# A change to a kernel

A Trainium2 kernel in Tile. Each change is traced through the code before it is run; then its result is given, and at the end why.

## The inputs

From the reference program:

~~~python
D_MODEL = 2048
BATCH = 1
SEQ = 256
DEPTH = 2
N_A_LAYERS = DEPTH // 2
N_B_LAYERS = DEPTH - N_A_LAYERS
CONV_WIDTH = 31
N_HEADS = 16
HEAD_DIM = D_MODEL // N_HEADS
D_FF = -(-(8 * D_MODEL) // (3 * 256)) * 256
BRANCHES = ((128, 1), (512, 4), (2048, 16))
BLOCK = 128
RMS_EPS = 1e-6
LN_EPS = 1e-5
kernel_name = "yoco_conformer_dilated_alibi"
_drawn_inputs = setup_inputs
def setup_inputs(seed: int = 0) -> dict:
    key = jax.random.key(seed)
    ks = jax.random.split(key, 24)
    D, F, W = D_MODEL, D_FF, CONV_WIDTH
    def dense(k, shape, fan_in):
        return jax.random.normal(k, shape, jnp.float32) * (fan_in ** -0.5)
    def gain(k, shape):
        return 1.0 + 0.02 * jax.random.normal(k, shape, jnp.float32)
    def bias(k, shape):
        return 0.02 * jax.random.normal(k, shape, jnp.float32)
    return {
        "x": jax.random.normal(ks[0], (BATCH, SEQ, D), jnp.float32),
        "a_norm_g": gain(ks[1], (N_A_LAYERS, D)),
        "conv_w1": dense(ks[2], (N_A_LAYERS, D, 2 * D), D),
        "conv_b1": bias(ks[3], (N_A_LAYERS, 2 * D)),
        "conv_dw": dense(ks[4], (N_A_LAYERS, W, D), W),
        "conv_dw_b": bias(ks[5], (N_A_LAYERS, D)),
        "conv_ln_g": gain(ks[6], (N_A_LAYERS, D)),
        "conv_ln_b": bias(ks[7], (N_A_LAYERS, D)),
        "conv_w2": dense(ks[8], (N_A_LAYERS, D, D), D),
        "conv_b2": bias(ks[9], (N_A_LAYERS, D)),
        "kv_norm_g": gain(ks[10], (D,)),
        "w_k": dense(ks[11], (D, D), D),
        "w_v": dense(ks[12], (D, D), D),
        "b_norm_g": gain(ks[13], (N_B_LAYERS, D)),
        "w_q": dense(ks[14], (N_B_LAYERS, D, D), D),
        "w_o": dense(ks[15], (N_B_LAYERS, D, D), D),
        "ffn_norm_g": gain(ks[16], (DEPTH, D)),
        "ffn_w_gate": dense(ks[17], (DEPTH, D, F), D),
        "ffn_w_up": dense(ks[18], (DEPTH, D, F), D),
        "ffn_w_down": dense(ks[19], (DEPTH, F, D), F),
        "final_norm_g": gain(ks[20], (D,)),
    }
def setup_inputs(seed=0):
    import zlib
    import numpy as np
    out = dict(_drawn_inputs(seed))
    spreads = {}
    factors = {'a_norm_g': 3.868,
     'conv_b1': 3.753,
     'conv_ln_g': 3.528,
     'conv_ln_b': 4.124,
     'kv_norm_g': 7.289,
     'b_norm_g': 8.0,
     'ffn_norm_g': 3.105,
     'final_norm_g': 2.864}
    for name, (base, spread) in spreads.items():
        noise = np.random.default_rng([zlib.crc32(name.encode()), seed]).standard_normal(out[name].shape)
        drawn = base * np.exp(spread * noise) if base else spread * noise
        out[name] = __import__('jax').numpy.asarray(drawn.astype(out[name].dtype))
    for name, factor in factors.items():
        out[name] = (out[name] * factor).astype(out[name].dtype)
    return out
~~~

## The kernel

This version passes the check below.

~~~python
from contextlib import ExitStack, nullcontext
import numpy as np
import concourse.bass as bass
import concourse.tile as tile
from concourse import mybir
from concourse._compat import with_exitstack
F32 = mybir.dt.float32
F32R = mybir.dt.float32r
AF = mybir.ActivationFunctionType
ALU = mybir.AluOpType
AX = mybir.AxisListType
PSUM = bass.MemoryType.PSUM
P = 128
D = 2048
S = 256
DT = D // P
F = 5632
FT = F // P
NH = 16
TAPS = 31
PAD = TAPS - 1
RMS_EPS = 1e-6
LN_EPS = 1e-5
SCALE = P ** -0.5
SLOPES = [2.0 ** (-8.0 * (h + 1) / NH) for h in range(NH)]
BRANCHES = ((128, 1), (512, 4), (2048, 16))
GK, NB = 4, 256
GKV, NBV = 2, 512
RAW, AHEAD = 3, 2
NATIVE = 4
TAPS_OF = [(6, 0)] * 14 + [(6, 6), (3, 16)]
_VEC = {}
_NV = 0
for _n, _w in (("a_g", DT), ("b1", 2 * DT), ("dw", DT * TAPS), ("dw_b", DT), ("ln_g", DT), ("ln_b", DT),
               ("b2", DT), ("kv_g", DT), ("b_g", DT), ("f0_g", DT), ("f1_g", DT), ("eps", 2)):
    _VEC[_n] = _NV
    _NV += _w
C_ONES, C_ID, C_DIST, C_CNT = 0, P, 2 * P, 5 * P
_NC = 8 * P
def _constants():
    c = np.zeros((P, _NC), np.float32)
    c[:, C_ONES:C_ONES + P] = 1.0 / D
    c[:, C_ID:C_ID + P] = np.eye(P, dtype=np.float32)
    p = np.arange(P)[:, None]
    k = np.arange(P)[None, :]
    for i, (qo, ko) in enumerate(((0, 0), (P, 0), (P, P))):
        dist = (p + qo) - (k + ko)
        cnt = np.zeros((P, P), np.float32)
        for window, dil in BRANCHES:
            cnt += (dist >= 0) & (dist % dil == 0) & (dist <= window)
        c[:, C_DIST + i * P:C_DIST + (i + 1) * P] = np.where(cnt > 0, dist, 1e30)
        c[:, C_CNT + i * P:C_CNT + (i + 1) * P] = cnt
    return c
FIRST, LINE = 16512, 512
def _up(n, k):
    return -(-n // k) * k
def _bc(ap, n):
    return ap.unsqueeze(1).broadcast_to([ap.shape[0], n, ap.shape[1]])
@with_exitstack
def trunk(ctx: ExitStack, tc: tile.TileContext, xT, vec, const, w1, w2, wk, wv, wq, wo, wg0, wu0, wd0, wg1, wu1, wd1, fing, out):
    nc = tc.nc
    fp = ctx.enter_context(tc.tile_pool(name="fp", bufs=1))
    vecs = fp.tile([P, _NV], F32, name="vecs")
    small = {n: [fp.tile([P, 8], F32, name=f"{n}{i}") for i in range(k)] for n, k in (("table", 2), ("rstdn", 1), ("den", 3), ("m", 2), ("ss", 2))}
    turn = dict.fromkeys(small, 0)
    used_b = _up(4 * _NV, 32) + 32 * sum(map(len, small.values()))
    fp.tile([P, (_up(FIRST + used_b, LINE) - FIRST - used_b) // 4], F32, name="fill")
    def little(name, n):
        i = turn[name]
        turn[name] = (i + 1) % len(small[name])
        return small[name][i][:, 0:n]
    cp = ctx.enter_context(tc.tile_pool(name="cp", bufs=1))
    rp = ctx.enter_context(tc.tile_pool(name="rp", bufs=1))
    wp = ctx.enter_context(tc.tile_pool(name="wp", bufs=1))
    sp = ctx.enter_context(tc.tile_pool(name="sp", bufs=2))
    cst = cp.tile([P, _NC], F32, name="cst")
    nc.scalar.dma_start(vecs[:, 0:3 * DT], vec[:, 0:3 * DT])
    ones = cst[:, C_ONES:C_ONES + P]
    ident = cst[:, C_ID:C_ID + P]
    rms_eps, ln_eps = (vecs[:, _VEC["eps"] + i:_VEC["eps"] + i + 1] for i in range(2))
    distm = cst[:, C_DIST:C_DIST + 3 * P]
    cnt = cst[:, C_CNT:C_CNT + 3 * P]
    def v(name, i, n=1):
        o = _VEC[name] + i
        return vecs[:, o:o + n]
    hT = rp.tile([P, DT, S], F32, name="hT")
    def new_x(pool, name, n=DT):
        return pool.tile([P, n, 2, S], F32R, name=name)
    blocks = []
    def plan(w, u, kt_n, gk=GK):
        blocks.extend((w, u, g, gk) for g in range(kt_n // gk))
    TURNS = ((0, 0), (1, 0), (0, 1), (1, 1), (0, 2), (0, 3), (1, 2), (1, 3))
    blocks.extend((w1, u, g, GK) for u, g in TURNS)
    for u in range(2, DT):
        plan(w1, u, DT)
    for g in range(DT // GK):
        blocks.extend((w2, u, g, GK) for u in range(2))
    for u in range(2, DT // 2):
        plan(w2, u, DT)
    for wg, wu, wd in ((wg0, wu0, wd0), (wg1, wu1, wd1)):
        for u in range(FT // 2):
            plan(wg, u, DT)
            plan(wu, u, DT)
        if wd is wd1:
            for c in range(D // NBV):
                plan(wd, c, FT, GKV)
        else:
            for u in range(DT // 2):
                plan(wd, u, FT)
            for c in range(D // NBV):
                plan(wv, c, DT, GKV)
            for w in (wk, wq, wo):
                for u in range(DT // 2):
                    plan(w, u, DT)
    first_ff = next(i for i, b in enumerate(blocks) if b[0] is wg0)
    ready = []
    used = [0]
    conv_pool = []
    def emit_block():
        i = len(ready)
        w, u, g, gk = blocks[i]
        shape = [P, gk, GK * NB // gk]
        native = NATIVE if g == 0 and (w is w1 or w is w2 and u < 2) else 0
        by_dma = i > first_ff and i % 2 == 1
        lo = None
        if native:
            raw = conv_pool[0].tile(shape, F32, name="rawn", bufs=2)
        else:
            raw = wp.tile(shape, F32, name="raw", bufs=RAW)
        hi = None
        if native < gk:
            hi = wp.tile(shape, F32R, name="whi", bufs=AHEAD + 2)
            lo = wp.tile(shape, F32R, name="wlo", bufs=AHEAD + 2)
        src = w[u, g].rearrange("p (k n) -> p k n", k=gk)
        with_x = w is w1 and u == 0
        step = gk if not with_x else 1 if g == 0 else 2
        for s in range(0, gk, step):
            if with_x:
                load_x(GK * g + s, step)
            part = slice(s, s + step)
            nc.sync.dma_start(raw[:, part, :], src[:, part, :])
            part = slice(max(s, native), s + step)
            if part.start < part.stop:
                nc.scalar.copy(hi[:, part, :], raw[:, part, :])
                if by_dma:
                    nc.scalar.activation(lo, hi.bitcast(F32), AF.Copy, scale=-1.0)
                    nc.gpsimd.dma_start(lo, src, accum_op=ALU.add)
                    continue
                eng = nc.gpsimd if (w is w1 and u > 1) or (w is w2 and u < 2 and (u, g) in ((0, 1), (1, 1), (0, 2))) else nc.vector
                eng.tensor_tensor(out=lo[:, part, :], in0=raw[:, part, :], in1=hi[:, part, :].bitcast(F32), op=ALU.subtract)
        ready.append((raw, hi, lo))
        if with_x and g == DT // GK - 1:
            x_loaded()
    def next_block(w, u, g, ahead=AHEAD):
        i = used[0]
        used[0] += 1
        assert blocks[i][:3] == (w, u, g)
        while len(ready) < min(len(blocks), i + 1 + ahead + (i > first_ff and ahead > 0)):
            emit_block()
        return ready[i]
    queue = []
    def later(n, fn):
        queue.append([n, fn])
    def tick():
        for e in queue:
            e[0] -= 1
        for e in [e for e in queue if e[0] < 0]:
            queue.remove(e)
            e[1]()
    def flush():
        while queue:
            tick()
    one = ctx.enter_context(tc.tile_pool(name="one", bufs=1, space=PSUM))
    psum = []
    narrow_first = [False]
    def block(bk, x, hi, lo, tiles, kt_n):
        def wide():
            for kt, j, m, ws in tiles:
                nc.tensor.matmul(bk[:, m, :, :], hi[:, j, ws], x[:, kt, :, :], start=kt == 0, stop=kt == kt_n - 1 and m_last,
                                 skip_group_check=True)
        def narrow():
            for kt, j, m, ws in tiles:
                nc.tensor.matmul(bk[:, m, 0, :], lo[:, j, ws], x[:, kt, 0, :], start=False, stop=kt == kt_n - 1 and not m_last,
                                 skip_group_check=True)
        m_last = narrow_first[0] and tiles[0][0] > 0
        for fn in (narrow, wide) if m_last else (wide, narrow):
            fn()
        narrow_first[0] = not m_last
    def bank2():
        return psum[-1].tile([P, 2, 2, S], F32, name="pp", bufs=2)
    def aux(shape):
        return psum[-1].tile(shape, F32, name="aux", bufs=3 if len(psum) > 1 else 5)
    def project(w, u, kt_n, x):
        bk = bank2()
        for g in range(kt_n // GK):
            hi, lo = next_block(w, u, g)[1:]
            block(bk, x, hi, lo, [(g * GK + j, j, m, slice(m * P, (m + 1) * P)) for j in range(GK) for m in range(2)], kt_n)
            tick()
        return bk
    def project_mixed(w, units, x, xf):
        bks = [aux([P, 2, S]) if i else psum[-1].tile([P, 2, S], F32, name="pp", bufs=2) for i in range(len(units))]
        for u, g in TURNS if len(units) > 1 else [(0, g) for g in range(DT // GK)]:
            raw, hi, lo = next_block(w, units[u], g)
            for j in range(GK):
                kt = g * GK + j
                for m in range(2):
                    if kt < NATIVE:
                        passes = ((raw, xf[:, j, :]),)
                    else:
                        passes = ((hi, x[:, kt, 0, :]), (hi, x[:, kt, 1, :]), (lo, x[:, kt, 0, :]))
                    for i, (a, b) in enumerate(passes):
                        nc.tensor.matmul(bks[u][:, m, :], a[:, j, m * P:(m + 1) * P], b, start=kt == 0 and m == 0 and i == 0,
                                         stop=kt == DT - 1 and i == len(passes) - 1, skip_group_check=True)
            tick()
            if g == DT // GK - 1:
                yield bks[u]
    def project_pair(w, xf, x, bks):
        parts = [next_block(w, u, 0, 0)[0] for u in range(2)]
        for s in range(0, GK, 2):
            for bk, raw in zip(bks, parts):
                for kt in (s, s + 1):
                    for m in range(2):
                        nc.tensor.matmul(bk[:, m, 0, :], raw[:, kt, m * P:(m + 1) * P], xf[:, kt, :], start=kt == 0, stop=False,
                                         skip_group_check=True)
            yield
        for g in range(1, DT // GK):
            for u, bk in enumerate(bks):
                hi, lo = next_block(w, u, g, 0)[1:]
                tiles = [(g * GK + j, j, m, slice(m * P, (m + 1) * P)) for j in range(GK) for m in range(2)]
                for wide in ((True, False), (False, True))[u]:
                    for kt, j, m, ws in tiles:
                        if not wide:
                            nc.tensor.matmul(bk[:, m, 0, :], lo[:, j, ws], x[:, kt, 0, :], start=False, stop=False, skip_group_check=True)
                        else:
                            nc.tensor.matmul(bk[:, m, :, :], hi[:, j, ws], x[:, kt, :, :], start=False, stop=kt == DT - 1,
                                             skip_group_check=True)
                yield
    def project_nat(w, c, x, kt_n=DT, done=None):
        n = kt_n // GKV
        held = AHEAD + 1 if done else 0
        if done:
            outs = [aux([P, NBV]) for _ in range(2)]
        else:
            bk = bank2()
            outs = [bk[:, t, :, :].rearrange("p a b -> p (a b)") for t in range(2)]
        def tiles(hi, lo, g, j, t):
            kt = g * GKV + j
            o = outs[t]
            ts = slice(t * P, (t + 1) * P)
            nc.tensor.matmul(o, x[:, kt, 0, ts], hi[:, j, :], start=kt == 0, stop=False)
            nc.tensor.matmul(o, x[:, kt, 0, ts], lo[:, j, :], start=False, stop=False)
            nc.tensor.matmul(o, x[:, kt, 1, ts], hi[:, j, :], start=False, stop=kt == kt_n - 1)
        for g in range(n - held):
            hi, lo = next_block(w, c, g)[1:]
            for j in range(GKV):
                for t in range(2):
                    tiles(hi, lo, g, j, t)
            tick()
        last = []
        for t in range(2) if done else ():
            for g in range(n - held, n):
                if t == 0:
                    last.append(next_block(w, c, g)[1:])
                for j in range(GKV):
                    tiles(*last[g - n + held], g, j, t)
            done(t, outs[t])
        return outs
    def collect(bk, pool, name, bufs):
        t = pool.tile([P, 2, S], F32, name=name, bufs=bufs)
        nc.scalar.copy(t, bk[:, :, 1, :])
        nc.vector.tensor_tensor(out=t, in0=bk[:, :, 0, :], in1=t, op=ALU.add)
        return t
    def split_scaled(x, i, g):
        nc.scalar.activation(x[:, i, 0, :], hT[:, i, :], AF.Identity, scale=g)
        nc.vector.scalar_tensor_tensor(out=x[:, i, 1, :], in0=hT[:, i, :], scalar=g, in1=x[:, i, 0, :].bitcast(F32),
                                       op0=ALU.mult, op1=ALU.subtract)
    def table(func, ins):
        with tc.issue_after(ins):
            nc.scalar.activation(little("table", 1), ones[:, 0:1], func)
    class Norm:
        def __init__(self):
            self.acc = sp.tile([P, 2, S], F32, name="sqacc", bufs=2)
            self.n = 0
        def add(self, pair, square=nc.scalar, add=nc.gpsimd):
            sq = sp.tile([P, 2, S], F32, name="sq") if self.n else self.acc
            if square is nc.scalar:
                nc.scalar.activation(sq, pair, AF.Square)
            else:
                square.tensor_tensor(out=sq, in0=pair, in1=pair, op=ALU.mult)
            if self.n:
                add.tensor_tensor(out=self.acc, in0=self.acc, in1=sq, op=ALU.add)
            self.n += 1
        def rstd(self):
            st = aux([P, S])
            for i in range(2):
                nc.tensor.matmul(st, ones, self.acc[:, i, :], start=i == 0, stop=i == 1)
            r = sp.tile([P, S], F32, name="rstd")
            nc.scalar.activation(r, st, AF.Sqrt, bias=rms_eps)
            nc.vector.reciprocal(r, r)
            self.r = r
        def rstd_nat(self):
            st = aux([P, 2])
            for t in range(2):
                for i in range(2):
                    nc.tensor.matmul(st[:, t:t + 1], self.acc[:, i, t * P:(t + 1) * P], ones[:, 0:1], start=i == 0, stop=i == 1)
            r = little("rstdn", 2)
            nc.scalar.activation(r, st, AF.Sqrt, bias=rms_eps)
            nc.vector.reciprocal(r, r)
            self.rn = r
    def residual(bk, u, bias, norm):
        h2 = hT[:, 2 * u:2 * u + 2, :]
        if bias is None:
            nc.vector.tensor_tensor(out=h2, in0=bk[:, :, 0, :], in1=h2, op=ALU.add)
        else:
            for i in range(2):
                nc.vector.scalar_tensor_tensor(out=h2[:, i, :], in0=bk[:, i, 0, :], scalar=v(bias, 2 * u + i), in1=h2[:, i, :],
                                               op0=ALU.add, op1=ALU.add)
        nc.vector.tensor_tensor(out=h2, in0=bk[:, :, 1, :], in1=h2, op=ALU.add)
        norm.add(h2)
    def out_proj(w, kt_n, x, bias, g, first=()):
        nx = new_x(rp, "x")
        norm = Norm()
        for u in range(DT // 2):
            residual(first[u] if u < len(first) else project(w, u, kt_n, x), u, bias, norm)
            for i in (2 * u, 2 * u + 1):
                split_scaled(nx, i, v(g, i))
        return nx, norm
    x = new_x(rp, "x")
    norm = Norm()
    with tc.tile_pool(name="cv", bufs=1) as cv, tc.tile_pool(name="cvu", bufs=1) as cvu:
        conv_psum = ExitStack()
        psum.append(conv_psum.enter_context(tc.tile_pool(name="psc", bufs=1, space=PSUM)))
        conv_pool.append(cv)
        cT = cv.tile([P, DT, S], F32, name="cT")
        xf = cv.tile([P, NATIVE, S], F32, name="xf")
        diag = cv.tile([P, sum(n for _, n in TAPS_OF), P], F32, name="diag", tag="z")
        up = cvu.tile([P, DT, PAD + S], F32, name="up")
        nc.gpsimd.memset(up[:, :, 0:PAD], 0.0)
        warm = little("table", 1)
        nc.scalar.activation(warm, up[:, 0, 0:1], AF.Identity)
        def load_x(kt, n):
            nc.sync.dma_start(hT[:, kt:kt + n, :], xT[:, kt:kt + n, :])
            for j in range(kt, kt + n):
                if j < NATIVE:
                    nc.vector.tensor_scalar(out=xf[:, j, :], in0=hT[:, j, :], scalar1=v("a_g", j), scalar2=None, op0=ALU.mult)
                else:
                    split_scaled(x, j, v("a_g", j))
        def x_loaded():
            nc.sync.dma_start(cst, const)
            nc.sync.dma_start(vecs[:, 3 * DT:], vec[:, 3 * DT:])
            for j in range(0, DT, 2):
                norm.add(hT[:, j:j + 2, :], *((nc.gpsimd, nc.gpsimd) if j < 4 else (nc.scalar, nc.vector)))
        shift = None
        def glu(bk, j):
            nc.vector.tensor_tensor(out=bk, in0=bk, in1=_bc(norm.r, 2), op=ALU.mult)
            gate = cv.tile([P, S], F32, name="gate", bufs=2)
            sigmoid = nc.scalar.activation(gate, bk[:, 0, :], AF.Sigmoid, bias=v("b1", DT + j))
            nc.vector.scalar_tensor_tensor(out=up[:, j, PAD:], in0=bk[:, 1, :], scalar=v("b1", j), in1=gate, op0=ALU.add, op1=ALU.mult)
            return sigmoid.ins
        on_diag = [(j, k) for j in range(DT) for k in range(TAPS_OF[j][1])]
        n_diag = len(on_diag)
        def set_diag(i):
            j, k = on_diag[i]
            nc.scalar.activation(diag[:, i, :], ident, AF.Copy, scale=v("dw", j * TAPS + k))
        def conv(j):
            n_pool, n_pe = TAPS_OF[j]
            n_vec = TAPS - n_pool - n_pe
            acc = [aux([P, S]) for _ in range(3 if j == DT - 1 else 2)]
            pe_acc = acc[-1]
            begun = n_pe > 0 and j < DT - 1
            parts = []
            leaves = 0
            def tap(k):
                return up[:, j, k:k + S], v("dw", j * TAPS + k)
            def on_pe():
                for k in range(n_pe):
                    nc.tensor.matmul(pe_acc, diag[:, on_diag.index((j, k)), :], tap(k)[0], start=k == 0, stop=k == n_pe - 1)
            def on_vector(k, i):
                win, w = tap(k)
                if i < 2 and not (i and begun):
                    nc.scalar.activation(acc[i], win, AF.Copy, scale=w)
                else:
                    nc.vector.scalar_tensor_tensor(out=acc[i % 2], in0=win, scalar=w, in1=acc[i % 2], op0=ALU.mult, op1=ALU.add)
            def products(lo, hi):
                for k in range(lo, hi):
                    if k % 4 == 0:
                        parts.append(cv.tile([P, 4, S], F32, name="prod", bufs=3))
                    dst = parts[-1][:, k % 4, :]
                    if k == n_pool:
                        nc.scalar.activation(dst, shift, AF.Copy, scale=-1.0)
                    else:
                        win, w = tap(TAPS - n_pool + k)
                        if k == 0:
                            i = nc.scalar.activation(dst, win, AF.Identity, scale=w, bias=v("dw_b", j))
                        else:
                            i = nc.scalar.activation(dst, win, AF.Copy, scale=w)
                        last_product[:] = [i.ins]
            def step(n):
                if n == 0:
                    nonlocal leaves
                    leaves = n_pool + (shift is not None)
                if n == 0 and n_pe:
                    on_pe()
                vector = [i for i in range(n_vec) if i * 4 // n_vec == n]
                if j == DT - 1:
                    for i in vector:
                        on_vector(n_pe + i, i)
                if n < 2:
                    products(*((0, 4) if n == 0 else (4, leaves)))
                if j < DT - 1:
                    for i in vector:
                        on_vector(n_pe + i, i)
                a = parts[0]
                if n == 2:
                    for q in range(4, leaves, 4):
                        m = min(4, leaves - q)
                        nc.gpsimd.tensor_tensor(out=a[:, 0:m, :], in0=a[:, 0:m, :], in1=parts[q // 4][:, 0:m, :], op=ALU.add)
                    for m in (2, 1):
                        nc.gpsimd.tensor_tensor(out=a[:, 0:m, :], in0=a[:, 0:m, :], in1=a[:, m:2 * m, :], op=ALU.add)
                if n == 3:
                    for i, b in enumerate(acc):
                        nc.vector.tensor_tensor(out=cT[:, j, :], in0=b, in1=cT[:, j, :] if i else a[:, 0, :], op=ALU.add)
            return step
        def set_shift():
            nonlocal shift
            st = aux([P, S])
            nc.tensor.matmul(st, ones, cT[:, 0, :], start=True, stop=True)
            shift = cv.tile([P, S], F32, name="shift")
            nc.scalar.activation(shift, st, AF.Copy, scale=float(DT))
        last_product = []
        st = one.tile([P, 2, S], F32, name="st", tag="one")
        left = []
        sqa = []
        def stats(j):
            if j in (0, DT - 2, DT - 1):
                sq = cv.tile([P, S], F32, name=f"sq{j}", bufs=1)
                nc.scalar.activation(sq, cT[:, j, :], AF.Square)
                if j == 0:
                    sqa.append(sq)
            else:
                sq = cv.tile([P, S], F32, name="sq", bufs=2)
                nc.scalar.activation(sq, cT[:, j, :], AF.Square)
                if j < DT - 3:
                    nc.gpsimd.tensor_tensor(out=sqa[0], in0=sqa[0], in1=sq, op=ALU.add)
            nc.tensor.matmul(st[:, 0, :], ones, cT[:, j, :], start=j == 0, stop=j == DT - 1, skip_group_check=True)
            if j == DT - 3:
                nc.tensor.matmul(st[:, 1, :], ones, sqa[0], start=False, stop=False, skip_group_check=True)
            if j >= DT - 3:
                nc.tensor.matmul(st[:, 1, :], ones, sq, start=False, stop=j == DT - 1, skip_group_check=True)
        for j in range(DT):
            if j != 1:
                product = project_mixed(w1, (j, j + 1) if j == 0 else (j,), x, xf)
            bk = next(product)
            if j == 0:
                norm.rstd()
                later(6, set_shift)
                later(8, lambda: nc.gpsimd.tensor_tensor(out=cT[:, 0:2, :], in0=cT[:, 0:2, :], in1=_bc(shift, 2), op=ALU.subtract))
            with tc.high_priority() if j != 1 else nullcontext():
                sigmoid = glu(bk, j)
            step = conv(j)
            for n in range(4):
                later(n, lambda step=step, n=n: step(n))
            if 4 <= j < 13:
                with tc.issue_after(sigmoid):
                    for k in range((j - 4) * n_diag // 9, (j - 3) * n_diag // 9):
                        set_diag(k)
            if j < DT - 3:
                later(12, lambda j=j: stats(j))
            else:
                left.append(j)
        flush()
        table(AF.Sqrt, last_product[-1])
        for _ in range(3):
            emit_block()
        for j in left:
            stats(j)
        conv_psum.close()
        psum.append(ctx.enter_context(tc.tile_pool(name="ps", bufs=1, space=PSUM)))
        z = cv.tile([P, DT, 2, S], F32R, name="z", tag="z")
        bks = [bank2(), bank2()]
        pair = project_pair(w2, cT, z, bks)
        with tc.manual_schedule(engines={mybir.EngineType.Activation, mybir.EngineType.DVE, mybir.EngineType.Pool}):
            mu = cv.tile([P, S], F32, name="mu", tag="shift")
            rl = sp.tile([P, S], F32, name="rstd")
            groups = [(0, 1), (1, 1)] + [(j, 2) for j in range(2, DT, 2)]
            def centred(j, n, eng, m):
                c2 = cT[:, j:j + n, :]
                eng.tensor_tensor(out=c2, in0=c2, in1=_bc(m, n), op=ALU.subtract)
            def scaled(j, n):
                c2 = cT[:, j:j + n, :]
                nc.vector.tensor_tensor(out=c2, in0=c2, in1=_bc(st[:, 1, :], n), op=ALU.mult)
                for q in range(j, j + n):
                    nc.scalar.activation(cT[:, q, :], cT[:, q, :], AF.Silu, bias=v("ln_b", q), scale=v("ln_g", q))
            def parted(j, n):
                nc.vector.tensor_copy(z[:, j:j + n, 0, :], cT[:, j:j + n, :])
                nc.vector.tensor_tensor(out=z[:, j:j + n, 1, :], in0=cT[:, j:j + n, :], in1=z[:, j:j + n, 0, :].bitcast(F32), op=ALU.subtract)
            nc.scalar.activation(rl, st[:, 0, :], AF.Square)
            nc.scalar.copy(mu, st[:, 0, :])
            centred(*groups[0], nc.vector, st[:, 0, :])
            nc.vector.tensor_tensor(out=rl, in0=st[:, 1, :], in1=rl, op=ALU.subtract)
            nc.scalar.activation(rl, rl, AF.Sqrt, bias=ln_eps)
            centred(*groups[1], nc.vector, st[:, 0, :])
            for j, n in groups[5:]:
                centred(j, n, nc.gpsimd, mu)
            nc.vector.reciprocal(st[:, 1, :], rl)
            for i, (j, n) in enumerate(groups):
                if 2 <= i < 5:
                    centred(j, n, nc.vector, st[:, 0, :])
                scaled(j, n)
                if j in (1, 2):
                    next(pair)
                if j >= 8:
                    parted(j - 4, 2)
                if j == 10:
                    next(pair)
                    next(pair)
            emit_block()
            parted(12, 2)
            next(pair)
            parted(14, 2)
            next(pair)
            emit_block()
            emit_block()
            next(pair)
            next(pair)
            parted(0, 2)
            parted(2, 2)
        x, norm = out_proj(w2, DT, z, "b2", "f0_g", bks)
    silu = []
    def ffn_hidden(ff, wg, wu, x, norm):
        hid = new_x(ff, "hid", FT)
        for u in range(FT // 2):
            if u == 0:
                later(1, norm.rstd)
            bg = project(wg, u, DT, x)
            t = collect(bg, ff, "t", 4)
            nc.gpsimd.tensor_tensor(out=t, in0=t, in1=_bc(norm.r, 2), op=ALU.mult)
            silu.append(nc.scalar.activation(t, t, AF.Silu).ins)
            nc.gpsimd.tensor_tensor(out=t, in0=t, in1=_bc(norm.r, 2), op=ALU.mult)
            o = collect(project(wu, u, DT, x), ff, "t", 4)
            nc.vector.tensor_tensor(out=o, in0=o, in1=t, op=ALU.mult)
            nc.scalar.copy(hid[:, 2 * u:2 * u + 2, 0, :], o)
            nc.gpsimd.tensor_tensor(out=hid[:, 2 * u:2 * u + 2, 1, :], in0=o, in1=hid[:, 2 * u:2 * u + 2, 0, :].bitcast(F32),
                                    op=ALU.subtract)
        return hid
    with tc.tile_pool(name="ff", bufs=1) as ff:
        x, norm = out_proj(wd0, FT, ffn_hidden(ff, wg0, wu0, x, norm), None, "kv_g")
    with tc.tile_pool(name="at", bufs=1) as ap:
        vn = ap.tile([P, 2, D], F32, name="vn")
        kT = ap.tile([P, DT, S], F32, name="kT")
        o = new_x(ap, "o")
        def head(h, q):
            e = ap.tile([P, 3 * P], F32, name="e", bufs=3)
            den = little("den", 2)
            pT = ap.tile([P, 3, P], F32, name="pT", bufs=2)
            halves = ((0, slice(0, P)), (1, slice(P, 3 * P)))
            def weights():
                sc = aux([P, 3 * P])
                nc.tensor.matmul(sc[:, 0:P], q[:, 0:P], kT[:, h, 0:P], start=True, stop=True)
                nc.tensor.matmul(sc[:, P:3 * P], q[:, P:S], kT[:, h, :], start=True, stop=True)
                nc.vector.scalar_tensor_tensor(out=e, in0=distm, scalar=-SLOPES[h] / SCALE, in1=sc, op0=ALU.mult, op1=ALU.add)
                m = little("m", 2)
                for t, sl in halves:
                    nc.vector.tensor_reduce(out=m[:, t:t + 1], in_=e[:, sl], axis=AX.X, op=ALU.max)
                nc.vector.tensor_scalar(out=m, in0=m, scalar1=-SCALE, scalar2=None, op0=ALU.mult)
                for t, sl in halves:
                    nc.scalar.activation(e[:, sl], e[:, sl], AF.Exp, bias=m[:, t:t + 1], scale=SCALE)
                for t, sl in halves:
                    nc.vector.scalar_tensor_tensor(out=e[:, sl], in0=e[:, sl], scalar=1.0, in1=cnt[:, sl], op0=ALU.mult,
                                                   op1=ALU.mult, accum_out=den[:, t:t + 1])
                nc.vector.reciprocal(den, den)
                for t, sl in halves:
                    nc.scalar.activation(e[:, sl], e[:, sl], AF.Identity, scale=den[:, t:t + 1])
            def transpose():
                pt = one.tile([P, 3, P], F32, name="pt", tag="one")
                for a in range(3):
                    nc.tensor.transpose(pt[:, a, :], e[:, a * P:(a + 1) * P], ident)
                nc.scalar.copy(pT, pt)
            def values():
                po = aux([P, S])
                nc.tensor.matmul(po, vn[:, 0, h * P:(h + 1) * P], pT[:, 0:2, :], start=True, stop=False)
                nc.tensor.matmul(po[:, P:S], vn[:, 1, h * P:(h + 1) * P], pT[:, 2, :], start=False, stop=True)
                nc.scalar.copy(o[:, h, 0, :], po)
                nc.vector.tensor_tensor(out=o[:, h, 1, :], in0=po, in1=o[:, h, 0, :].bitcast(F32), op=ALU.subtract)
            for n, fn in zip((1, 3, 4) if h < NH - 2 else (0, 1, 2), (weights, transpose, values)):
                later(n, fn)
        later(1, norm.rstd)
        later(1, norm.rstd_nat)
        for c in range(D // NBV):
            bk = project_nat(wv, c, x)
            for t in range(2):
                nc.scalar.activation(vn[:, t, c * NBV:(c + 1) * NBV], bk[t], AF.Identity,
                                     scale=norm.rn[:, t:t + 1])
        for u in range(DT // 2):
            if u == DT // 2 - 1:
                for j in range(DT):
                    later(j // GK, lambda j=j: split_scaled(x, j, v("b_g", j)))
            t = collect(project(wk, u, DT, x), ap, "t", 3)
            nc.gpsimd.tensor_tensor(out=kT[:, 2 * u:2 * u + 2, :], in0=t, in1=_bc(norm.r, 2), op=ALU.mult)
        for u in range(DT // 2):
            qT = collect(project(wq, u, DT, x), ap, "t", 3)
            nc.vector.tensor_tensor(out=qT, in0=qT, in1=_bc(norm.r, 2), op=ALU.mult)
            for i in range(2):
                head(2 * u + i, qT[:, i, :])
        x, norm = out_proj(wo, DT, o, None, "f1_g")
    with tc.tile_pool(name="ff", bufs=1) as ff:
        hid = ffn_hidden(ff, wg1, wu1, x, norm)
        table(AF.Sqrt, silu[-1])
        both = new_x(rp, "x").bitcast(F32).rearrange("p t a s -> p (t a s)").rearrange("p (i t n) -> p i t n", i=2, t=2)
        hn, on = both[:, 0, :, :], both[:, 1, :, :]
        ss = [little("ss", 8) for t in range(2)]
        gain = []
        for c in range(D // NBV):
            gain.append(ff.tile([P, 2, S], F32, name="t", bufs=4).rearrange("p a b -> p (a b)"))
            nc.scalar.dma_start(gain[c], fing[:, c * NBV:(c + 1) * NBV])
        def turn_over(i, t):
            pt = aux([P, 4, P])
            for a in range(4):
                nc.tensor.transpose(pt[:, a, :], hT[:, 4 * i + a, t * P:(t + 1) * P], ident)
            nc.scalar.copy(hn[:, t, 4 * i * P:4 * (i + 1) * P], pt.rearrange("p a b -> p (a b)"))
        for i in range(DT // 4):
            for t in range(2):
                later(2 * i + t, lambda i=i, t=t: turn_over(i, t))
        def add(c, t, p):
            cs = slice(c * NBV, (c + 1) * NBV)
            nc.vector.tensor_tensor(out=hn[:, t, cs], in0=p, in1=hn[:, t, cs], op=ALU.add)
            nc.vector.scalar_tensor_tensor(out=on[:, t, cs], in0=hn[:, t, cs], scalar=1.0, in1=hn[:, t, cs], op0=ALU.mult, op1=ALU.mult,
                                           accum_out=ss[t][:, c:c + 1])
            if c < D // NBV - 1:
                nc.gpsimd.tensor_tensor(out=on[:, t, cs], in0=hn[:, t, cs], in1=gain[c], op=ALU.mult)
        for c in range(D // NBV - 1):
            bk = project_nat(wd1, c, hid, FT)
            for t in range(2):
                add(c, t, bk[t])
        for t in range(2):
            r = ss[t][:, 4:5]
            nc.vector.tensor_reduce(out=r, in_=ss[t][:, 0:3], axis=AX.X, op=ALU.add)
            nc.vector.tensor_scalar(out=r, in0=r, scalar1=1.0 / D, scalar2=RMS_EPS, op0=ALU.mult, op1=ALU.add)
        def done(t, p):
            c = D // NBV - 1
            add(c, t, p)
            r = ss[t][:, 5:6]
            nc.scalar.activation(r, ss[t][:, c:c + 1], AF.Sqrt, scale=1.0 / D, bias=ss[t][:, 4:5])
            nc.vector.reciprocal(r, r)
            for i, eng in ((0, nc.scalar), (2, nc.vector), (1, nc.scalar), (3, nc.vector)):
                cs = slice(i * NBV, (i + 1) * NBV)
                if i == c:
                    nc.vector.scalar_tensor_tensor(out=on[:, t, cs], in0=hn[:, t, cs], scalar=r, in1=gain[c], op0=ALU.mult, op1=ALU.mult)
                elif eng is nc.scalar:
                    nc.scalar.activation(on[:, t, cs], on[:, t, cs], AF.Identity, scale=r)
                else:
                    nc.vector.tensor_scalar(out=on[:, t, cs], in0=on[:, t, cs], scalar1=r, scalar2=None, op0=ALU.mult)
                (nc.scalar if eng is nc.scalar else nc.sync).dma_start(out[t, :, cs], on[:, t, cs])
        project_nat(wd1, D // NBV - 1, hid, FT, done)
def _rows(a):
    return np.ascontiguousarray(a.reshape(-1, P).T)
def _blocks(w, gk=GK, nb=NB):
    k, n = w.shape
    b = w.reshape(k // (gk * P), gk, P, n // nb, nb).transpose(3, 0, 2, 1, 4)
    return np.ascontiguousarray(b).reshape(n // nb, k // (gk * P), P, gk * nb)
def _layout(x, a_norm_g, conv_w1, conv_b1, conv_dw, conv_dw_b, conv_ln_g, conv_ln_b, conv_w2, conv_b2, kv_norm_g,
            w_k, w_v, b_norm_g, w_q, w_o, ffn_norm_g, ffn_w_gate, ffn_w_up, ffn_w_down, final_norm_g):
    dw = conv_dw[0].reshape(TAPS, DT, P).transpose(2, 1, 0).reshape(P, DT * TAPS)
    parts = [_rows(a_norm_g[0]), _rows(conv_b1[0]), dw, _rows(conv_dw_b[0]), _rows(conv_ln_g[0]), _rows(conv_ln_b[0]),
             _rows(conv_b2[0]), _rows(kv_norm_g), _rows(b_norm_g[0]), _rows(ffn_norm_g[0]), _rows(ffn_norm_g[1]),
             np.broadcast_to(np.float32([RMS_EPS, LN_EPS]), (P, 2))]
    w1 = conv_w1[0].reshape(D, 2, DT, P)[:, ::-1].transpose(0, 2, 1, 3).reshape(D, 2 * D)
    return {
        "xT": np.ascontiguousarray(x[0].T.reshape(DT, P, S).transpose(1, 0, 2)),
        "vec": np.ascontiguousarray(np.concatenate(parts, axis=1)),
        "const": _constants(),
        "w1": _blocks(w1), "w2": _blocks(conv_w2[0]), "wk": _blocks(w_k), "wv": _blocks(w_v, GKV, NBV), "wq": _blocks(w_q[0]),
        "wo": _blocks(w_o[0]),
        "wg0": _blocks(ffn_w_gate[0]), "wu0": _blocks(ffn_w_up[0]), "wd0": _blocks(ffn_w_down[0]),
        "wg1": _blocks(ffn_w_gate[1]), "wu1": _blocks(ffn_w_up[1]), "wd1": _blocks(ffn_w_down[1], GKV, NBV),
        "fing": np.ascontiguousarray(np.broadcast_to(final_norm_g, (P, D))),
    }
def kernel(**inputs):
    import concourse.bacc as bacc
    from concourse.bass_utils import run_bass_kernel_spmd
    arrays = _layout(**{n: np.asarray(a) for n, a in inputs.items()})
    nc = bacc.Bacc("TRN2", target_bir_lowering=False, num_devices=1)
    args = [nc.dram_tensor(n, a.shape, mybir.dt.from_np(a.dtype), kind="ExternalInput").ap() for n, a in arrays.items()]
    o = nc.dram_tensor("out", (2, P, D), F32, kind="ExternalOutput").ap()
    with tile.TileContext(nc) as tc:
        trunk(tc, *args, o)
    r = run_bass_kernel_spmd(nc, [arrays], core_ids=[0])
    got = r.results[0]["out"]
    return np.ascontiguousarray(got).reshape(1, S, D)
~~~

## The check

Each version is built for the chip and then run in the instruction-level simulator with its race detector on. The run must end, and the outputs must be finite and agree with the reference within bounds. A version can fail by a data race, a semaphore race, a deadlock, NaN or inf, wrong values, a read of memory that it has not written, or a refusal by the build. The simulator fills memory that was never written with NaN and refuses most reads of bytes that still belong to an earlier tile. Tile gives a tile its slot at its first write; tiles of one tag take their slots in the order in which the code first writes them, while other ready work may be reordered; a deadlock over slots is found when the kernel is built.

## Change 1, to the kernel above

~~~diff
--- before.py
+++ after.py
@@ -112,7 +112,6 @@
             for w in (wk, wq, wo):
                 for u in range(DT // 2):
                     plan(w, u, DT)
-    first_ff = next(i for i, b in enumerate(blocks) if b[0] is wg0)
     ready = []
     used = [0]
     conv_pool = []
@@ -121,13 +120,11 @@
         w, u, g, gk = blocks[i]
         shape = [P, gk, GK * NB // gk]
         native = NATIVE if g == 0 and (w is w1 or w is w2 and u < 2) else 0
-        by_dma = i > first_ff and i % 2 == 1
-        lo = None
         if native:
             raw = conv_pool[0].tile(shape, F32, name="rawn", bufs=2)
         else:
             raw = wp.tile(shape, F32, name="raw", bufs=RAW)
-        hi = None
+        hi = lo = None
         if native < gk:
             hi = wp.tile(shape, F32R, name="whi", bufs=AHEAD + 2)
             lo = wp.tile(shape, F32R, name="wlo", bufs=AHEAD + 2)
@@ -142,10 +139,6 @@
             part = slice(max(s, native), s + step)
             if part.start < part.stop:
                 nc.scalar.copy(hi[:, part, :], raw[:, part, :])
-                if by_dma:
-                    nc.scalar.activation(lo, hi.bitcast(F32), AF.Copy, scale=-1.0)
-                    nc.gpsimd.dma_start(lo, src, accum_op=ALU.add)
-                    continue
                 eng = nc.gpsimd if (w is w1 and u > 1) or (w is w2 and u < 2 and (u, g) in ((0, 1), (1, 1), (0, 2))) else nc.vector
                 eng.tensor_tensor(out=lo[:, part, :], in0=raw[:, part, :], in1=hi[:, part, :].bitcast(F32), op=ALU.subtract)
         ready.append((raw, hi, lo))
@@ -155,7 +148,7 @@
         i = used[0]
         used[0] += 1
         assert blocks[i][:3] == (w, u, g)
-        while len(ready) < min(len(blocks), i + 1 + ahead + (i > first_ff and ahead > 0)):
+        while len(ready) < min(len(blocks), i + 1 + ahead):
             emit_block()
         return ready[i]
     queue = []
@@ -173,29 +166,31 @@
     one = ctx.enter_context(tc.tile_pool(name="one", bufs=1, space=PSUM))
     psum = []
     narrow_first = [False]
-    def block(bk, x, hi, lo, tiles, kt_n):
+    def group(bk, x, parts, kt, kt_n):
+        tiles = [(kt + i * GK + j, hi[:, j, m * P:(m + 1) * P], lo[:, j, m * P:(m + 1) * P], m) for i, (hi, lo) in enumerate(parts)
+                 for j in range(GK) for m in range(2)]
+        turned = narrow_first[0] and kt > 0
         def wide():
-            for kt, j, m, ws in tiles:
-                nc.tensor.matmul(bk[:, m, :, :], hi[:, j, ws], x[:, kt, :, :], start=kt == 0, stop=kt == kt_n - 1 and m_last,
-                                 skip_group_check=True)
+            for k, hi, _, m in tiles:
+                nc.tensor.matmul(bk[:, m, :, :], hi, x[:, k, :, :], start=k == 0, stop=k == kt_n - 1 and turned, skip_group_check=True)
         def narrow():
-            for kt, j, m, ws in tiles:
-                nc.tensor.matmul(bk[:, m, 0, :], lo[:, j, ws], x[:, kt, 0, :], start=False, stop=kt == kt_n - 1 and not m_last,
-                                 skip_group_check=True)
-        m_last = narrow_first[0] and tiles[0][0] > 0
-        for fn in (narrow, wide) if m_last else (wide, narrow):
+            for k, _, lo, m in tiles:
+                nc.tensor.matmul(bk[:, m, 0, :], lo, x[:, k, 0, :], start=False, stop=k == kt_n - 1 and not turned, skip_group_check=True)
+        for fn in (narrow, wide) if turned else (wide, narrow):
             fn()
-        narrow_first[0] = not m_last
+        narrow_first[0] = not turned
     def bank2():
         return psum[-1].tile([P, 2, 2, S], F32, name="pp", bufs=2)
     def aux(shape):
         return psum[-1].tile(shape, F32, name="aux", bufs=3 if len(psum) > 1 else 5)
     def project(w, u, kt_n, x):
         bk = bank2()
-        for g in range(kt_n // GK):
-            hi, lo = next_block(w, u, g)[1:]
-            block(bk, x, hi, lo, [(g * GK + j, j, m, slice(m * P, (m + 1) * P)) for j in range(GK) for m in range(2)], kt_n)
-            tick()
+        n = kt_n // GK
+        for g in range(0, n, 2):
+            parts = [next_block(w, u, q)[1:] for q in range(g, min(g + 2, n))]
+            group(bk, x, parts, g * GK, kt_n)
+            for _ in parts:
+                tick()
         return bk
     def project_mixed(w, units, x, xf):
         bks = [aux([P, 2, S]) if i else psum[-1].tile([P, 2, S], F32, name="pp", bufs=2) for i in range(len(units))]
~~~

### Trace

1. The hunks in diff order.
 - Hunk 1 drops `first_ff`.
 - Hunk 2 drops `by_dma` and sets `hi = lo = None`. It does not touch tags `raw`, `whi` and `wlo`.
 - Hunk 3 drops the negated copy and the accumulating DMA into `lo`, so every split block takes the `tensor_tensor` subtract.
 - Hunk 4 drops the extra block of look-ahead in `next_block`.
 - Hunk 5 replaces `block` by `group(bk, x, parts, kt, kt_n)`, which issues the matmuls of one or two blocks into the banks of `pp`.
 - Hunk 6 makes `project` take blocks in pairs and call `tick()` once per part after the whole pair.

2. Hunks 1 to 3. Does any use of a removed name remain? `first_ff` appeared in `emit_block` and `next_block` only, and both uses are gone. A formerly odd block now runs `eng.tensor_tensor(out=lo..., in0=raw..., in1=hi....bitcast(F32), op=ALU.subtract)` on DVE. `raw` is loaded by `nc.sync.dma_start(raw[:, part, :], ...)` and `hi` is written by the ScalarE copy just above, so both inputs are written first. All operands are full 128-partition SBUF tiles. The value is w - hi, which is what -hi + w gave. Closed.

3. Hunks 4 and 6, slots. Does a pair need more than `bufs=AHEAD + 2` = 4 `whi`/`wlo` slots? `next_block` for block i emits through i+2, and the call for i+1 emits through i+3. That happens before the matmuls of i are written. Four tiles i to i+3 are then live, and i+3 takes the slot of i-1, whose matmuls an earlier `group` already issued. The pair itself waits only for i and i+1. `raw` has 3 slots, and each is released by its own copy and subtract. For `project_nat` with `done`, 3 blocks are held out of 4 slots, and `min(len(blocks), ...)` caps emission at the end. No cycle over slots arises.

4. Odd counts. With `kt_n` = DT, n = 4 and the pairs are (0,1) and (2,3). With `kt_n` = FT, n = 11 and the last trip is g = 10, where `range(g, min(g + 2, n))` yields one block. Order of `next_block` calls is still 0, 1, 2, ..., so `assert blocks[i][:3] == (w, u, g)` holds.

5. Hunk 5, flags. `bk[:, m, :, :]` is 2 × 256 × 4 = 2048 bytes, one bank per m. For kt = 0, `turned` is False, so `wide` goes first, and k = 0 carries `start` once in each bank. The Trainium skill's PSUM page says the first matmul of a group clears the bank's bits and later ones add where the bit is set; all later matmuls here have start False. In a middle trip such as kt = 8 with `turned` True, `narrow` adds to columns already set by k = 0. Indices: part 1, j = 3 gives kt + 4 + 3, so a pair covers kt to kt+7. The sums over hi and lo are complete. Closed.

6. Hunk 6, ticks. The total is still n per `project`, but two ticks now come after both blocks. Which deferred work must be written between two blocks of one pair? The `later` calls that meet `project` are examined below.
 - `later(1, norm.rstd)` in `ffn_hidden`: fires at the second tick, that is after pair (0,1). `norm.r` is first read after the project ends. Closed.
 - `later(j // GK, ... split_scaled(x, j, v("b_g", j)))` during the last wk project: this overwrites x[j]. Entries 0 to 3 fire at tick 1, after group 0 was read; entries 12 to 15 fire at tick 4, after pair (2,3). Later than or equal to the original point, and drained before wq begins. Closed.

7. Attention heads. `later(n, fn)` for `(1, 3, 4) if h < NH - 2 else (0, 1, 2)`. An entry with n fires at tick n+1.
 - Middle trip, heads 2u and 2u+1 pushed after wq project u: `weights` at tick 2 of the next project, `transpose` at tick 4, `values` at tick 1 of the one after. The written order of `e`, `pT`, `pt` and `aux` tiles among the heads is as before.
 - Heads 12 and 13, pushed after u = 6: `values` fires at tick 1 inside the first project of `out_proj(wo, DT, o, None, "f1_g")`. It writes `o[:, 12]` and `o[:, 13]`.
 - Heads 14 and 15, pushed after u = 7: `weights` at tick 1, `transpose` at tick 2, `values` at tick 3, all inside that same first wo project.

8. When does the first wo project read `o[:, 14]` and `o[:, 15]`? They belong to block g = 3, kt = 12 to 15.
 - Before the change: block 0, tick 1; block 1, tick 2; block 2, tick 3 with `values` for 14 and 15; block 3 reads them. The third tick falls exactly ahead of the read.
 - After the change: group(0,1), tick 1 (`weights` of 14, 15 and `values` of 12, 13), tick 2 (`transpose` of 14, 15). Then group(2,3) issues matmuls on `x[:, 8..15, ...]`, and only afterwards comes tick 3, which writes `nc.scalar.copy(o[:, h, 0, :], po)` and the subtract for h = 14, 15.
 The wide matmuls read `x[:, 14, :, :]` and `x[:, 15, :, :]` ahead of their only writes.

9. Could something else have filled those bytes, or could Tile move the read behind the write? `o = new_x(ap, "o")` is a fresh tile of pool `at`, and only `values` writes it, two slices per head. There is no memset. Tile tracks dependences in the order the code is traced, so a read traced before a write becomes a write-after-read edge: `values` waits for the matmul, not the reverse. The tile already has its slot from head 0, so the read is placed in `o`'s own bytes, which hold what the closed `ff` pool or nothing left there. No schedule avoids it.

10. Other uses of the pair ordering. `out_proj` on w2 starts project at u = 2 and its x is `z`, whose last parts `parted(0, 2)` and `parted(2, 2)` are written before the call. wd0 reads `hid`, all written inside `ffn_hidden`. wq reads `x` after the drain in step 6. wg1 reads `x` completed by `split_scaled` in `out_proj`. None of these depends on a tick inside a pair.

11. Weighing. The split by subtract, the slot counts, the accumulate flags and the odd last group all close. The one fault is certain on every schedule: the second pair of the first wo project reads `o` for heads 14 and 15, one tick before `values` writes them. The bytes were never written under that tile, so the check stops at that read before any finite wrong sum or NaN in the output could be judged. The forecast is a read of memory not written by its tile.

Verdict before the run: it reads memory that it has not written, or goes out of bounds (chance of passing: 3 in 100).

### Result

The version read memory that it had not written, or went out of bounds.

~~~text
RuntimeError: Attempt to read data for sbuf tensor o_9671 (id: 1216) accessed memory that's potentially conflicting with
  - hid_3462 (line 88, id: 367)
~~~

## Trying a fix

Steps 8 and 9 found this: o_9671 (id 1216) is the attention tile `o`, still unwritten for heads 14 and 15; hid_3462 (line 88, id 367) is the closed `ff` pool's `hid`, whose bytes lie there. Both `values` calls must fire by tick 2.

~~~diff
--- before.py
+++ after.py
@@ -578,5 +578,5 @@
                 nc.scalar.copy(o[:, h, 0, :], po)
                 nc.vector.tensor_tensor(out=o[:, h, 1, :], in0=po, in1=o[:, h, 0, :].bitcast(F32), op=ALU.subtract)
-            for n, fn in zip((1, 3, 4) if h < NH - 2 else (0, 1, 2), (weights, transpose, values)):
+            for n, fn in zip((1, 3, 4) if h < NH - 2 else (0, 1, 1), (weights, transpose, values)):
                 later(n, fn)
         later(1, norm.rstd)
~~~

With (0, 1, 1), tick 2 fires `transpose` and `values` of head 14, then those of head 15, all traced before the second pair reads `o`. Heads 12 and 13 are already written at tick 1. The single `pt` slot is freed by each `nc.scalar.copy(pT, pt)`, and two `pT` slots and three `aux` slots suffice, so no wait cycle appears. What remains is some fault hidden after attention, which the trace makes unlikely. Chance of passing: 92 in 100.

The patched version passed the check.

The pass confirms the new order for heads 14 and 15, in the simulator only, since the patched version was not run on a chip. The patch cures the fault and keeps every pair. It gives up the tick between `transpose` and `values` of those heads. "Both `values` calls must fire by tick 2" holds only while the first wo project stays paired; one tick per block there would also do.

## Why change 1 failed

The rule comes from the code and from Tile's tracking of dependences in traced order: a callback queued with `later` writes its tile only when `tick()` fires, and Tile does not make a read traced before that write wait for it. The original loop ticked after each block, so the third tick of the first wo project fell between block 2 and block 3 and protected the reads of heads 14 and 15.

A chip would be harmed (not run): the matmuls would multiply stale `hid` data and add it to the residual.

The trace in hindsight. The forecast was right. Steps 7 and 8 decided it: they count `values` of heads 14 and 15 at tick 3 of the first wo project and place the group of blocks 2 and 3 before that tick. Both hold on a recount. Step 9 left open whether the bytes hold "what the closed `ff` pool or nothing left there"; the message settles it in favour of the closed pool. Step 9 also rests on dependences following traced order, which agrees with the message. Step 1 miscounts the diff: it has five hunks, and what the trace calls hunks 5 and 6 is one hunk, which changes no later conclusion. The trace named no second fault, and the pass of the patched version, which keeps the pairs everywhere, agrees with the closings of steps 3, 5 and 10 in the simulator.

To carry over. When a change groups loop trips that also drive deferred callbacks, count for each pending callback which trip it now fires after, and check that its writes still precede the first traced read. Look first at callbacks that fire inside the same loop that reads what they write, as with the last two heads here.
